# A change to a kernel

A Trainium2 kernel in raw Bass. Each change is traced through the code before it is run; then its result is given, and at the end why.

## The inputs

From the reference program:

~~~python
D_MODEL = 2048
BATCH = 1
SEQ = 256
DEPTH = 2
N_MIXERS = 2
PLE_DIM = 256
D_FF = ((8 * D_MODEL // 3 + 255) // 256) * 256
EPS = 1e-6
GM_WIDTH = D_MODEL
GM_CHUNK = 128
GM_HEAD_DIM = 128
GM_HEADS = GM_WIDTH // GM_HEAD_DIM
S5_WIDTH = D_MODEL
S5_GROUP = 16
S5_GROUPS = S5_WIDTH // S5_GROUP
S5_STATE = 64
DT_MIN = 1e-3
DT_MAX = 1e-1
N_A = (DEPTH + 1) // 2
N_B = DEPTH // 2
kernel_name = "hybrid_gmlp_s5_interleaved_trunk"
~~~

The reference program's inputs, by name, type and shape:

~~~text
x: float32 [1, 256, 2048]
p: float32 [2, 1, 256, 256]
norm_mix: float32 [2, 2048]
norm_ffn: float32 [2, 2048]
norm_ple: float32 [2, 2048]
norm_final: float32 [2048]
gm_w_in: float32 [1, 2048, 4096]
gm_ln_g: float32 [1, 2048]
gm_ln_b: float32 [1, 2048]
gm_w_s: float32 [1, 16, 128, 128]
gm_b_s: float32 [1, 16, 128]
gm_w_out: float32 [1, 2048, 2048]
s5_w_in: float32 [1, 2048, 2048]
s5_a_re: float32 [1, 128, 64]
s5_a_im: float32 [1, 128, 64]
s5_log_dt: float32 [1, 128]
s5_b_re: float32 [1, 128, 64, 16]
s5_b_im: float32 [1, 128, 64, 16]
s5_c_re: float32 [1, 128, 16, 64]
s5_c_im: float32 [1, 128, 16, 64]
s5_d: float32 [1, 2048]
s5_w_out: float32 [1, 2048, 4096]
ffn_w1: float32 [2, 2048, 5632]
ffn_w3: float32 [2, 2048, 5632]
ffn_w2: float32 [2, 5632, 2048]
ple_w_gate: float32 [2, 2048, 2048]
ple_w_proj: float32 [2, 256, 2048]
~~~

## The kernel

This version passes the check below. Parts that the changes do not touch are left out, as marked.

~~~python
import math
from contextlib import ExitStack
import concourse.bass as bass
from concourse import mybir
F32 = mybir.dt.float32
F32R = mybir.dt.float32r
I32 = mybir.dt.int32
ACT = mybir.ActivationFunctionType
ALU = mybir.AluOpType
AX = mybir.AxisListType
P = 128
TOK = 256
D = 2048
KB = D // P
DFF = 5632
NW = 512
QB = NW // P
NT = D // NW
TK = 2
# ... lines 20 to 25 left out
CH = 16
ST = 64
T = 8
NC = TOK // T
PAIRS = GROUPS // 2
QP = 4
GB = 8
DUOS = KB // 2
DP = 2 * QP
STAGES = [("v", NT, 8), ("us", NT, 8), ("out0", NT, 8),
          ("up0a", 2 * FA, 8), ("dn0a", NT, 2 * FA), ("up0b", 2 * FB, 8), ("dn0b", NT, 2 * FB), ("gate0", NT, 9),
# ... lines 37 to 44 stand in the diff
        if name == "out1":
            order += [(name, n, j) for n, j in EARLY]
            order += [(name, n, j) for n in range(3, cols) for j in range(depth)]
        else:
            order += [(name, n, j) for n in range(cols) for j in range(depth)]
    return order
ORDER = plan()
TILES = len(ORDER)
INDEX = {key: t for t, key in enumerate(ORDER)}
DEPTH_OF = {name: depth for name, _, depth in STAGES}
def start(stage, n=0):
# ... lines 56 to 62 left out
COLUMNS = sorted(((end(s, n), s, n) for s, cols, _ in STAGES for n in range(cols)))
ACT_COUNT, Z_COUNT, X_COUNT = {}, {}, {}
for _, s_, n_ in COLUMNS:
    if not taken_by_dve(s_, n_):
        ACT_COUNT[s_, n_] = len(ACT_COUNT) + 1
    if s_ in ("us", "gate0", "gate1") or odd_up(s_, n_) or (s_ == "out1" and n_ % 2):
        Z_COUNT[s_, n_] = len(Z_COUNT) + 1
    if s_ in ("out0", "gate0", "gate1") or s_[:2] == "dn" or (s_ == "out1" and n_ % 2):
        X_COUNT[s_, n_] = len(X_COUNT) + 1
BANKS, OWNER = {}, {}
# ... lines 73 to 79 stand in the diff
            OWNER[c_] = (s_, n_)
TURN_OF = {key: c for c, key in OWNER.items()}
QUADS = [("x", n, n, 4 * n, 0, None, 4 + 2 * (n % 2)) for n in range(NT)]
def quads(stage, cols, block, row, after, per=1):
    for i, n in enumerate(cols):
        QUADS.append((stage, n, i, block + 4 * i, row, end(stage, n) + after, 4))
quads("us", range(NT), 16, None, 1)
quads("out0", range(NT), 0, 2, 1)
quads("up0a", range(1, 2 * FA, 2), 16, None, 1)
quads("up0b", range(1, 2 * FB, 2), 16, None, 1)
quads("dn0b", range(NT), 0, 4, 1)
quads("gate0", range(NT), 24, 1, 2)
quads("out1", range(1, 2 * NT, 2), 24, 3, 2)
quads("up1a", range(1, 2 * FA, 2), 0, None, 1)
quads("up1b", range(1, 2 * FB, 2), 0, None, 1)
quads("dn1b", range(NT), 24, 5, 1)
FIRST_Q = {}
# ... lines 97 to 104 stand in the diff
RMS = {"v": 0, "us": 0, "up0a": 1, "up0b": 1, "gate0": 2, "win": 3, "up1a": 4, "up1b": 4, "gate1": 5}
BUILD_A = [start("up0a", 2 * b) + 9 for b in range(FA)] + [start("dn0a", n) + 5 for n in range(NT)]
BUILD_A += [start("up0b", 2 * b) + 9 for b in range(FB)] + [start("dn0b") + 5]
BUILD_B = [t + 3 for t in BUILD_A]
CT_AT = [start("out0") + 12 + 4 * r for r in range(4)]
MIX_AT = [start("us", n) + 6 for n in range(NT)]
SET_AT = start("v", 1)
WT_AT = [start("v", 2) + 2, start("v", 2) + 6]
# ... lines 113 to 120 stand in the diff
class Chain:
    def __init__(self, eng, sem):
        self.eng, self.sem, self.n = eng, sem, 0
    def __call__(self, ins):
        ins.then_inc(self.sem, 1)
        self.n += 1
        self.eng.wait_ge(self.sem, self.n)
def trunk(nc, x, p, norm_mix, norm_ffn, norm_ple, norm_final, gm_w_in, gm_ln_g, gm_ln_b, gm_w_s, gm_b_s,
          gm_w_out, s5_w_in, s5_a_re, s5_a_im, s5_log_dt, s5_b_re, s5_b_im, s5_c_re, s5_c_im, s5_d,
          s5_w_out, ffn_w1, ffn_w3, ffn_w2, ple_w_gate, ple_w_proj, out):
    ctx = ExitStack()
    with ctx:
        def sem(name):
            return ctx.enter_context(nc.semaphore(name))
        KBYTE = 1024
        ARENA = 207 * KBYTE
# ... lines 137 to 139 left out
        def place(name, shape, dt=F32, at=None):
            size = 4
            for s in shape[1:]:
                size *= s
            if at is None:
                at = top[0]
                top[0] += (size + 31) // 32 * 32
                assert top[0] <= base + ARENA, name
            return nc.alloc_sbuf_tensor_at(name, shape, dt, offset=at)
        X = place("X", [P, 2, D])
        op_at = top[0]
        OP = place("OP", [P, 40, 2 * TOK], F32R)
        RAW = place("RAW", [P, RING, TK * NW])
        WHI = place("WHI", [P, RING, TK * NW], F32R)
        WLO = place("WLO", [P, RING, TK * NW], F32R)
        s_at = top[0]
        S = place("S", [P, 2, NW])
        Z = place("Z", [P, 2, NW])
        pt_at = top[0]
        PT = place("PT", [P, 2, 2 * TOK], F32R)
        IDENT = place("IDENT", [P, P])
        VEC = place("VEC", [P, 8, KB])
        RC = place("RC", [P, 7, 2])
        ROOT = place("ROOT", [P, 2])
        MS = place("MS", [P, 2])
        MSQ = place("MSQ", [P, 2])
        RHO = place("RHO", [P, PAIRS])
        STAT = place("STAT", [P, 2, 4 * 6])
        MV = place("MV", [P, 2, 2])
        LNR = place("LNR", [P, 2, 1])
        EPSB = place("EPSB", [P, 1])
        BSC = place("BSC", [P, HEADS])
        MASKC = place("MASKC", [P, CH])
        HALF = place("HALF", [P, 2])
        f_at = top[0]
        top[0] += 48 * KBYTE + 512
        assert top[0] <= base + ARENA, top[0] - base
        def f_view(name, shape, off, dt=F32):
# ... lines 178 to 180 left out
            assert off * KBYTE + size <= 48 * KBYTE + 512, name
            return place(name, shape, dt, at=f_at + int(off * KBYTE))
        def op_view(name, shape, off, dt=F32):
            return place(name, shape, dt, at=op_at + int(off * KBYTE))
# ... lines 185 to 194 left out
        LAMA = f_view("LAMA", [P, 2, PAIRS, T], 24)
        LAMD = f_view("LAMD", [P, 2, PAIRS, T], 28)
        PW = f_view("PW", [P, 18, PAIRS], 32)
        LP = f_view("LP", [P, 2, T + 1, PAIRS], 36.5)
# ... lines 199 to 203 left out
        ROT = op_view("ROT", [P, 2, PAIRS, NC], 64)
        CN = f_view("CN", [P, 2, KB, ST], 0)
        CT = f_view("CT", [P, 2, PAIRS, CH], 8)
        RA = f_view("RA", [P, 2, PAIRS // 2, NC // 2], 32)
        RB = f_view("RB", [P, 2, PAIRS // 2, NC // 2], 36)
        ROTP = f_view("ROTP", [P, 5, 2, PAIRS], 42)
        QT = f_view("QT", [P, QP, 2, CH, T], 16)
        DT = f_view("DT", [P, QP, 2, CH, T], 20)
        QS = f_view("QS", [P, QP, 2, P], 32)
        EXP = f_view("EXP", [P, T, CH, T], 36)
        TA = f_view("TA", [P, QP, CH, T], 40)
        TB = f_view("TB", [P, QP, CH, T], 42)
        BBAR = f_view("BBAR", [P, 2, QP, CH], 44)
        BB = f_view("BB", [P, 2, QP, 2 * CH], 44.5)
        DG = f_view("DG", [P, CH, T], 45.5)
        BRAW = f_view("BRAW", [P, 2, QP, CH], 46)
        TQ = [f_view(f"TQ{i}", [P, 2, QP, 2, P], 8 * i) for i in range(2)]
        TD = [f_view(f"TD{i}", [P, 2, QP, 2, P], 16 + 8 * i) for i in range(2)] + [op_view("TD2", [P, 2, QP, 2, P], 8)]
        TKK = [f_view(f"TK{i}", [P, 2, GB, P], 32 + 8 * i) for i in range(2)] + [op_view("TK2", [P, 2, GB, P], 16)]
        TE = [op_view(f"TE{i}", [P, 2, DP, NC], 32 + 2 * i) for i in range(2)]
        CA = op_view("CA", [P, 2, DP * NC], 36)
        CB = op_view("CB", [P, 2, DP * NC], 38)
        CV = op_view("CV", [P, 2, DP * NC], 40)
        SD = [op_view(f"SD{i}", [P, 2, DP, NC], 42 + 2 * i) for i in range(2)]
        RT = [op_view(f"RT{i}", [P, DP, NC], 46 + i) for i in range(2)]
        UC = place("UC", [P, QB, T, NC], at=pt_at)
        UP = [op_view(f"UP{i}", [P, QB, GB, NC], 24 + 4 * i) for i in range(2)]
        YP = place("YP", [P, DP, 2, NC], at=s_at)
        YG = place("YG", [P, 2, T, NC], at=s_at + 2 * KBYTE)
        VAL = f_view("VAL", [P, 2, NW], 0)
        GF = f_view("GF", [P, D], 0)
        ON = f_view("ON", [P, 2, D], 8)
        PS = ctx.enter_context(nc.psum_tensor("PS", [P, 8, NW], F32))
        tabq = nc.dram_tensor("tabq", (KB, P, QP * 2 * P), F32).ap()
        tabd = nc.dram_tensor("tabd", (KB, P, QP * 2 * P), F32).ap()
        tabk = nc.dram_tensor("tabk", (KB, P, T * P), F32).ap()
        tabe = nc.dram_tensor("tabe", (2, P, PAIRS * NC), F32).ap()
        ud = nc.dram_tensor("ud", (NT, QB, P, T * NC), F32).ap()
        yd = nc.dram_tensor("yd", (DUOS, 2 * GB, CH, T, NC), F32).ap()
        raw_in = [sem(f"raw_in{s}") for s in range(RING)]
        hi_ready = sem("hi_ready")
        lo_ready = sem("lo_ready")
        split_used = sem("split_used")
        act_took = sem("act_took")
# ... lines 248 to 251 left out
        operand_ready = sem("operand_ready")
# ... lines 253 to 296 left out
        exp_ready = sem("exp_ready")
        q_out = sem("q_out")
        d_out = sem("d_out")
        k_out = sem("k_out")
        tq_in = [sem(f"tq_in{i}") for i in range(2)]
        te_in = [sem(f"te_in{i}") for i in range(2)]
        td_in = [sem(f"td_in{i}") for i in range(3)]
        core_ready = sem("core_ready")
        rt_ready = sem("rt_ready")
# ... lines 306 to 312 stand in the diff
        sd_ready = sem("sd_ready")
        out_of = sem("out_of")
        yp_ready = sem("yp_ready")
        yd_in = sem("yd_in")
        yg_in = sem("yg_in")
        y_hi = sem("y_hi")
        y_ready = sem("y_ready")
        g_in = sem("g_in")
        xg_ready = sem("xg_ready")
        on_v = sem("on_v")
        on_s = sem("on_s")
        out_done = sem("out_done")
        block = ctx.enter_context(nc.Block())
        def acc(stage, n):
            b = BANKS[stage, n]
            return PS[:, b:b + 2, :]
        def weight_of(stage, n, j):
# ... lines 330 to 349 left out
        def _(sp):
# ... lines 351 to 375 left out
            for ri, cw in enumerate((s5_c_re, s5_c_im)):
                sp.dma_start(CN[:, ri, :, :], cw[0].rearrange("(b g) c s -> (g c) b s", g=GB)).then_inc(c_in, 16)
            def load_b(b):
                if b:
                    sp.wait_ge(b_used, b)
                for ri, bw in enumerate((s5_b_re, s5_b_im)):
                    sp.dma_start(BRAW[:, ri, :, :], bw[0].rearrange("(q g) s c -> (g s) q c", g=2)[:, QP * b:QP * b + QP, :]
# ... lines 383 to 385 left out
            for i in range(4):
# ... lines 387 to 389 left out
                ri, half = i // 2, i % 2
                size = PAIRS // 2 * NC
                sp.dma_start(tabe[ri, :, size * half:size * half + size],
                             ROT[:, ri, PAIRS // 2 * half:PAIRS // 2 * (half + 1), :].rearrange("p q k -> p (q k)")
# ... lines 394 to 412 left out
            def load_te(d):
                if d >= 2:
                    sp.wait_ge(sd_ready, d - 1)
                sp.dma_start(TE[d % 2][:, :, :, :].rearrange("p r q k -> p r (q k)"),
                             tabe.rearrange("r p n -> p r n")[:, :, DP * NC * d:DP * NC * (d + 1)]).then_inc(te_in[d % 2], 16)
            def load_td(d):
                if set_before(d) is not None:
                    sp.wait_ge(out_of, set_before(d) + 1)
                sp.dma_start(TD[DSET[d]][:, :, :, :, :].rearrange("p b q r n -> p b (q r n)"), duo(tabd, d)).then_inc(td_in[DSET[d]], 16)
            def load_tk(d):
                sp.dma_start(TKK[DSET[d]][:, :, :, :].rearrange("p b g n -> p (b g) n"),
                             tabk[2 * d:2 * d + 2].rearrange("b (g c) (j n) -> (c j) (b g) n", g=GB, j=T)).then_inc(td_in[DSET[d]], 16)
# ... lines 425 to 439 left out
            load_tq(1)
            loads_to(g0 + 23)
            load_te(1)
            loads_to(g0 + 26)
            load_td(1)
            loads_to(g0 + 29)
            load_tk(1)
            loads_to(W0 + 9)
            sp.wait_ge(split_used, W0)
# ... lines 449 to 480 stand in the diff
                    if g == INTO_AT[d - 2] - W0 + 12 + d % 2:
                        load_te(d)
                for d in range(3, DUOS):
                    if g == OUT_AT[set_before(d)] - W0 + 9:
# ... lines 485 to 495 stand in the diff
            sp.dma_start(GF[:, :], norm_final.unsqueeze(0).to_broadcast([P, D])).then_inc(g_in, 16)
            loads_to(TILES)
            rows = lambda th: out[0, P * th:P * th + P, :]
            sp.wait_ge(on_v, 1)
            sp.dma_start(rows(0)[:, 0:3 * NW], ON[:, 0, 0:3 * NW]).then_inc(out_done, 16)
            sp.wait_ge(on_s, 1)
            sp.dma_start(rows(1)[:, 0:3 * NW], ON[:, 1, 0:3 * NW]).then_inc(out_done, 16)
            sp.wait_ge(on_v, 2)
            sp.dma_start(out[0].rearrange("(h p) d -> p h d", p=P)[:, :, 3 * NW:], ON[:, :, 3 * NW:]).then_inc(out_done, 16)
            sp.wait_ge(out_done, 16 * 3)
        @block.gpsimd
        def _(pool):
# ... lines 508 to 533 left out
            for j in range(1, T):
                G_.tensor_copy(LAMA[:, :, :, j], LP[:, :, j, :])
            for j in range(T - 1):
                G_.tensor_copy(LAMD[:, :, :, j], LP[:, :, T - j, :])
            step(G_.tensor_copy(LAMD[:, :, :, T - 1], LP[:, :, 1, :]))
# ... lines 539 to 550 left out
            for m in range(5):
                n = 1 << m
                for h in range(2):
                    pairs = slice(size * h, size * h + size)
                    old = ROT[:, :, pairs, 0:n]
                    turn = lambda ri: ROTP[:, m, ri, pairs].unsqueeze(1).unsqueeze(3).to_broadcast([P, 2, size, n])
# ... lines 557 to 563 left out
            small = lambda i: TA[:, i, :, :].rearrange("p c j -> p (c j)")[:, 0:QP * CH].rearrange("p (q c) -> p q c", q=QP)
            shape = [P, QP, CH, T]
            for b in range(KB):
                pairs = slice(QP * b, QP * b + QP)
                fac = lambda ri: FAC[:, ri, pairs].unsqueeze(2).to_broadcast([P, QP, CH])
# ... lines 569 to 576 left out
                bbar = lambda ri: BBAR[:, ri, :, :].unsqueeze(3).to_broadcast(shape)
                down = lambda ri: LAMD[:, ri, pairs, :].unsqueeze(2).to_broadcast(shape)
# ... lines 579 to 592 left out
                G_.tensor_tensor(BB[:, :, :, :].rearrange("p r q (g c) -> p (r q) g c", g=2),
                                 BBAR[:, :, :, :].rearrange("p r q c -> p (r q) c").unsqueeze(2).to_broadcast([P, 2 * QP, 2, CH]),
                                 HALF[:, :].unsqueeze(1).unsqueeze(3).to_broadcast([P, 2 * QP, 2, CH]), ALU.mult)
# ... lines 596 to 598 left out
                c = lambda ri: CT[:, ri, pairs, :].unsqueeze(3).to_broadcast(shape)
                up = lambda ri: LAMA[:, ri, pairs, :].unsqueeze(2).to_broadcast(shape)
# ... lines 601 to 607 left out
            def decay(d):
                G_.tensor_copy(RT[d % 2][:, :, 1:NC],
                               RHO[:, DP * d:DP * d + DP].unsqueeze(2).to_broadcast([P, DP, NC - 1])).then_inc(rt_ready, 1)
            pool.wait_ge(split_used, end("dn0b", NT - 1))
            for i in range(2):
                G_.memset(RT[i][:, :, 0:1], 0.0)
                last = G_.memset(SD[i][:, :, :, 0:1], 0.0)
            last.then_inc(core_ready, 1)
            for d in range(DUOS):
# ... lines 617 to 625 left out
        def _(act):
            A_ = nc.scalar
            done = [0]
            def section():
# ... lines 630 to 636 left out
                A_.activation(WHI[:, t % RING, :], RAW[:, t % RING, :], ACT.Copy).then_inc(hi_ready, 1)
# ... lines 638 to 640 left out
            def high(q):
                _, n, _, block_, row, _, bank = QUADS[q]
                for h in range(2):
                    act.wait_ge(turned, 2 * q + h + 1)
                    if row is None:
                        A_.activation(OP[:, block_ + 2 * h:block_ + 2 * h + 2, 0:TOK],
                                      PS[:, bank + h, :].rearrange("p (k t) -> p k t", t=TOK), ACT.Copy).then_inc(operand_hi, 1)
                    else:
                        for m in range(2):
                            k = 4 * QUADS[q][2] + 2 * h + m
                            last = A_.activation(OP[:, block_ + 2 * h + m, 0:TOK], PS[:, bank + h, TOK * m:TOK * m + TOK],
                                                 ACT.Identity, scale=VEC[:, row, k:k + 1])
                        last.then_inc(operand_hi, 1)
            def quad_of(stage, n, hook):
                q = FIRST_Q[stage] + n
                until(QUADS[q][5] + 1)
                high(q)
            def take(stage, n, dst, func, scaled=True):
# ... lines 659 to 661 left out
                for th in range(2):
                    if scaled:
                        last = A_.activation(dst(th), acc(stage, n)[:, th, :], func, scale=RC[:, RMS[stage], th:th + 1])
                    else:
                        last = A_.activation(dst(th), acc(stage, n)[:, th, :], func)
                last.then_inc(act_took, 1)
            in_s = lambda th: S[:, th, :]
            in_z = lambda th: Z[:, th, :]
            def root(i):
                act.wait_ge(ms_ready, i + 1)
                A_.activation(ROOT[:, :], MS[:, :], ACT.Sqrt, bias=EPSB[:, 0:1]).then_inc(root_ready, 1)
# ... lines 673 to 678 left out
            A_.activation(VEC[:, :, :].rearrange("p v k -> p (v k)"), PS[:, 6, 0:P], ACT.Copy).then_inc(vec_ready, 1)
# ... lines 680 to 690 left out
            for n in range(NT):
                if n == 1:
                    until(SET_AT + 1)
                    act.wait_ge(set_done, 1)
                    A_.activation(SA[:, :, :], PS[:, 6, 0:3 * PAIRS].rearrange("p (v k) -> p v k", v=3), ACT.Copy)
                    A_.activation(BSC[:, :], PS[:, 6, 3 * PAIRS:3 * PAIRS + HEADS], ACT.Copy).then_inc(p_ready, 1)
                    act.wait_ge(p_turned, 1)
                    A_.activation(PT[:, :, 0:TOK], PS[:, 7, :].rearrange("p (k t) -> p k t", t=TOK), ACT.Copy).then_inc(pt_hi, 1)
                if n == 2:
                    for i in range(2):
                        until(WT_AT[i] + 1)
                        act.wait_ge(wt_done, i + 1)
                        A_.activation(WT[:, 8 * i:8 * i + 8, :].rearrange("p (b h) t -> p b (h t)", b=2),
                                      PS[:, 6:8, :], ACT.Copy).then_inc(wt_ready, 1)
                        if i == 0:
                            act.wait_ge(angle_ready, 1)
                            A_.activation(PW[:, 8:10, :], PW[:, 8:10, :], ACT.Sin).then_inc(sine_ready, 1)
                until(end("v", n))
                take("v", n, lambda th: V[:, th, NW * n:NW * n + NW], ACT.Gelu_apprx_tanh)
            for n in range(NT):
                if n == 0:
                    until(end("v", NT - 1) + 1)
                    act.wait_ge(ln_var, 1)
                    A_.activation(LNR[:, :, :], MV[:, :, 1:2], ACT.Sqrt, bias=EPSB[:, 0:1]).then_inc(ln_root, 1)
# ... lines 715 to 719 left out
            def turn_c(r):
                until(CT_AT[r] + 1)
                act.wait_ge(ct_done, r + 1)
                for ri in range(2):
                    last = A_.activation(CT[:, ri, 4 * QP * r:4 * QP * (r + 1), :].rearrange("p q c -> p (q c)"),
                                         PS[:, 6, 256 * ri:256 * ri + 256], ACT.Copy, scale=(-1.0 if ri else 1.0))
# ... lines 726 to 737 left out
            def tables(b):
# ... lines 739 to 742 left out
                A_.activation(QS[:, :, :, :].rearrange("p (h q) r n -> p h (q r n)", h=2), PS[:, 6:8, :], ACT.Copy).then_inc(qs_ready, 1)
# ... lines 744 to 747 left out
                taps = PS[:, 6, 0:P].rearrange("p (c d) -> p c d", d=T)
                for j in range(T):
                    last = A_.activation(EXP[:, j, :, j:T], taps[:, :, 0:T - j], ACT.Copy)
# ... lines 751 to 772 left out
                        quad_of(stage, n, 2)
                if last:
                    until(end(stage, NT - 1) + 5)
                    root(i)
            ups("up0a", FA, 0)
            for n in range(NT):
                tables(FA + n)
            ups("up0b", FB, FA + NT)
            tables(KB - 1)
# ... lines 782 to 811 stand in the diff
                if W0 + g == end("out1", 1):
                    take("out1", 1, in_s, ACT.Sigmoid, scaled=False)
                if W0 + g == end("out1", 2):
                    act.wait_ge(z_ready, Z_COUNT["out1", 1])
                    take("out1", 2, lambda th: VAL[:, th, :], ACT.Copy, scaled=False)
            quad_of("out1", 0, 2)
            for n in range(1, NT):
                if n > 1:
                    until(end("out1", 2 * n))
                    take("out1", 2 * n, lambda th: VAL[:, th, :], ACT.Copy, scaled=False)
                until(end("out1", 2 * n + 1))
                take("out1", 2 * n + 1, in_s, ACT.Sigmoid, scaled=False)
                quad_of("out1", n, 2)
            until(end("out1", 2 * NT - 1) + 5)
# ... lines 826 to 828 left out
            A_.activation(PT[:, :, 0:TOK], PS[:, 7, :].rearrange("p (k t) -> p k t", t=TOK), ACT.Copy).then_inc(pt_hi, 1)
# ... lines 830 to 836 left out
            A_.activation(ON[:, 1, 0:3 * NW], ON[:, 1, 0:3 * NW], ACT.Copy, scale=RC[:, 6, 1:2]).then_inc(on_s, 1)
        @block.vector
        def _(dve):
# ... lines 840 to 853 left out
            def low(q):
                _, n, _, block_, row, _, bank = QUADS[q]
                for h in range(2):
                    dve.wait_ge(operand_hi, 2 * q + h + 1)
                    if row is None:
                        blocks = slice(block_ + 2 * h, block_ + 2 * h + 2)
                        V_.tensor_tensor(OP[:, blocks, TOK:2 * TOK], PS[:, bank + h, :].rearrange("p (k t) -> p k t", t=TOK),
                                         OP[:, blocks, 0:TOK].bitcast(F32), ALU.subtract).then_inc(operand_ready, 1)
                    else:
                        for m in range(2):
                            k = 4 * QUADS[q][2] + 2 * h + m
                            b = block_ + 2 * h + m
                            last = V_.scalar_tensor_tensor(OP[:, b, TOK:2 * TOK], PS[:, bank + h, TOK * m:TOK * m + TOK],
                                                           VEC[:, row, k:k + 1], OP[:, b, 0:TOK].bitcast(F32),
                                                           ALU.mult, ALU.subtract)
                        last.then_inc(operand_ready, 1)
            def quad_of(stage, n, hook):
                q = FIRST_Q[stage] + n
                until(QUADS[q][5] + 2)
# ... lines 873 to 920 left out
            def v_stats(n):
                dve.wait_ge(act_took, ACT_COUNT["v", n])
# ... lines 923 to 933 left out
            V_.tensor_tensor(PT[:, :, TOK:2 * TOK], PS[:, 7, :].rearrange("p (k t) -> p k t", t=TOK),
# ... lines 935 to 1020 left out
            for n in (1, 2, 4):
                pause()
                last = lambda ri: LP[:, ri, n:n + 1, :].to_broadcast([P, n, PAIRS])
# ... lines 1024 to 1046 left out
            for n in range(NT):
# ... lines 1048 to 1050 left out
                dve.wait_ge(act_took, ACT_COUNT["us", n])
                dve.wait_ge(mixed, n + 1)
                for th in range(2):
                    for m in range(QB):
                        h = QB * n + m
                        c = slice(P * m, P * m + P)
                        last = V_.scalar_tensor_tensor(Z[:, th, c], PS[:, 6 + th, c], BSC[:, h:h + 1], S[:, th, c],
# ... lines 1058 to 1076 left out
            def ups(stage, pairs):
                i_rms = RMS[stage]
                dve.wait_ge(rc_ready, i_rms + 1)
                for i in range(pairs):
# ... lines 1081 to 1084 left out
                    dve.wait_ge(act_took, ACT_COUNT[stage, n - 1])
# ... lines 1086 to 1091 left out
            def gated(stage, n, other):
                dve.wait_ge(act_took, ACT_COUNT[stage, n])
                V_.tensor_tensor(Z[:, :, :], S[:, :, :], other, ALU.mult).then_inc(z_ready, 1)
                dve.wait_ge(z_ready, Z_COUNT[stage, n])
                c = n // 2 if stage == "out1" else n
# ... lines 1097 to 1101 left out
            def gates(stage, i):
                for n in range(NT):
                    until(end(stage, n))
                    gated(stage, n, PS[:, 6:8, :])
                    quad_of(stage, n, 2)
                moments()
                until(end(stage, NT - 1) + 7)
                reciprocal(i)
            ups("up0a", FA)
            for n in range(NT):
                add_acc("dn0a", n)
            ups("up0b", FB)
# ... lines 1114 to 1124 stand in the diff
                both = lambda x_: x_.unsqueeze(1).to_broadcast([P, 2, DP * NC])
                inc = PS[:, 4 + d % 2, :].rearrange("p (r n) -> p r n", r=2)
                dve.wait_ge(te_in[d % 2], 16 * (d // 2 + 1))
                dve.wait_ge(in_done, d + 1)
                V_.tensor_tensor(CA[:, :, :], inc, both(cos), ALU.mult)
                V_.tensor_tensor(CB[:, :, :], inc, both(sin), ALU.mult).then_inc(inc_free, 1)
                dve.wait_ge(inc_free, d + 1)
                V_.tensor_tensor(CV[:, 0, :], CA[:, 0, :], CB[:, 1, :], ALU.add)
                step(V_.tensor_tensor(CV[:, 1, :], CA[:, 1, :], CB[:, 0, :], ALU.subtract))
                dve.wait_ge(rt_ready, d + 1)
                for ri in range(2):
                    last = V_.tensor_tensor_scan(CB[:, ri, :], flat(RT[d % 2][:, :, :]), CV[:, ri, :], 0.0, ALU.mult, ALU.add)
                last.then_inc(rt_used, 1)
                dve.wait_ge(rt_used, d + 1)
                V_.tensor_tensor(CV[:, :, :], CB[:, :, :], both(cos), ALU.mult)
                step(V_.tensor_tensor(CA[:, :, :], CB[:, :, :], both(sin), ALU.mult))
                if d >= 2:
                    dve.wait_ge(out_of, d - 1)
                part = lambda x_, ri: x_[:, ri, :].rearrange("p (q k) -> p q k", k=NC)[:, :, 0:NC - 1]
                V_.tensor_tensor(SD[d % 2][:, 0, :, 1:NC], part(CV, 0), part(CA, 1), ALU.subtract)
                V_.tensor_tensor(SD[d % 2][:, 1, :, 1:NC], part(CV, 1), part(CA, 0), ALU.add).then_inc(sd_ready, 1)
                dve.wait_ge(sd_ready, d + 1)
            def y_low(d):
                dve.wait_ge(y_hi, d + 1)
                V_.tensor_tensor(OP[:, 2 * d:2 * d + 2, TOK:2 * TOK].rearrange("p b (k i) -> p b k i", i=T),
                                 YG[:, :, :, :].rearrange("p b i k -> p b k i"),
# ... lines 1151 to 1157 stand in the diff
                        u_chunks(n)
# ... lines 1159 to 1165 stand in the diff
            quad_of("out1", 0, 2)
            for n in range(1, NT):
                until(end("out1", 2 * n + 1))
                gated("out1", 2 * n + 1, VAL[:, :, :])
                quad_of("out1", n, 2)
            moments()
            until(end("out1", 2 * NT - 1) + 7)
            reciprocal(4)
            until(PT1_AT + 2)
            dve.wait_ge(pt_hi, 2)
            V_.tensor_tensor(PT[:, :, TOK:2 * TOK], PS[:, 7, :].rearrange("p (k t) -> p k t", t=TOK),
# ... lines 1177 to 1182 left out
            for n in range(NT):
                until(end("gate1", n))
                gated("gate1", n, PS[:, 6:8, :])
# ... lines 1186 to 1195 left out
        def _(pe):
            T_ = nc.tensor
            def tile(t, dst, block_, first, last_one):
                slot = t % RING
                pe.wait_ge(lo_ready, t + 1)
                for kk in range(TK):
                    f = slice(NW * kk, NW * kk + NW)
                    for th in range(2):
# ... lines 1204 to 1206 left out
                        T_.matmul(dst[:, th, :], hi, WHI[:, slot, f], start=begin, stop=False)
                        T_.matmul(dst[:, th, :], hi, WLO[:, slot, f], start=False, stop=False)
                        last = T_.matmul(dst[:, th, :], lo, WHI[:, slot, f], start=False, stop=finish)
                last.then_inc(split_used, 1)
            def OP_of(k):
                return PT[:, k - 100, :] if k >= 100 else OP[:, k, :]
            def turn(q):
                stage, n, i, _, row, _, bank = QUADS[q]
                if stage == "x":
                    pe.wait_ge(x_in[n], 16)
                    if n == 1:
                        pe.wait_ge(vec_ready, 1)
                    if n >= 2:
# ... lines 1220 to 1225 stand in the diff
                        pe.wait_ge(x_ready, X_COUNT[stage, n])
                for m in range(QB):
                    for th in range(2):
                        src = Z[:, th, P * m:P * m + P] if row is None else X[:, th, NW * i + P * m:NW * i + P * m + P]
                        at = TOK * (m % 2) + P * th
                        last = T_.transpose(PS[:, bank + m // 2, at:at + P], src, IDENT[:, :])
                    if m % 2:
                        last.then_inc(turned, 1)
            def free(stage, n):
# ... lines 1235 to 1238 left out
                if not taken_by_dve(s, m):
                    pe.wait_ge(act_took, ACT_COUNT[s, m])
                elif odd_up(s, m):
                    pe.wait_ge(z_ready, Z_COUNT[s, m])
                else:
                    pe.wait_ge(x_ready, X_COUNT[s, m])
            def set_up():
                pe.wait_ge(operand_ready, 8)
                pe.wait_ge(s5_in, 64)
                pe.wait_ge(ldt_spread, 1)
                for i in range(3):
                    T_.transpose(PS[:, 6, PAIRS * i:PAIRS * i + PAIRS], AN[:, i, :], IDENT[0:PAIRS, 0:PAIRS])
                T_.transpose(PS[:, 6, 3 * PAIRS:3 * PAIRS + HEADS], BS[:, :], IDENT[0:HEADS, 0:HEADS]).then_inc(set_done, 1)
# ... lines 1252 to 1258 stand in the diff
                        last = T_.transpose(PS[:, 7, at:at + P], PN[:, th, P * f:P * f + P], IDENT[:, :])
                last.then_inc(p_turned, 1)
            def turn_ws(i):
                if i == 0:
                    pe.wait_ge(ws_masked, 1)
                    pe.wait_ge(pt_ready, 1)
                    pe.wait_ge(p_ready, 1)
                else:
                    pe.wait_ge(wt_ready, i)
                for h in range(8):
                    last = T_.transpose(PS[:, 6 + h // 4, P * (h % 4):P * (h % 4) + P], WN[:, 8 * i + h, :], IDENT[:, :])
                last.then_inc(wt_done, 1)
            def mix(n):
# ... lines 1272 to 1276 left out
                for th in range(2):
                    for m in range(QB):
                        h = QB * n + m
                        last = T_.matmul(PS[:, 6 + th, P * m:P * m + P], WT[:, h, :], V[:, th, P * h:P * h + P], start=True, stop=True)
                last.then_inc(mixed, 1)
            def turn_c(r):
# ... lines 1283 to 1287 left out
                for ri in range(2):
                    for i in range(4):
                        for g in range(2):
                            at = 4 * QP * CH * ri + QP * CH * i
                            last = T_.matmul(PS[ST * g:ST * g + ST, 6, at:at + QP * CH], CN[:, ri, 4 * r + i, :],
# ... lines 1293 to 1295 left out
            def turn_tables(b):
# ... lines 1297 to 1301 left out
                for i in range(2 * QP):
                    last = T_.transpose(PS[:, 6 + i // 4, P * (i % 4):P * (i % 4) + P],
                                        QT[:, i // 2, i % 2, :, :].rearrange("p c j -> p (c j)"), IDENT[:, :])
                last.then_inc(qt_done, 1)
            def taps(b):
                pe.wait_ge(d_ready, b + 1)
                pe.wait_ge(qs_ready, b + 1)
                T_.matmul(PS[:, 6, 0:P], IDENT[:, :], DG[:, :, :].rearrange("p c j -> p (c j)"), start=True, stop=False)
                for k in range(QP):
                    for ri in range(2):
                        last = T_.matmul(PS[32 * k:32 * k + 32, 6, 0:P], BB[:, ri, k, :],
                                         DT[:, k, ri, :, :].rearrange("p c j -> p (c j)"), start=False, stop=(ri == 1))
# ... lines 1314 to 1317 left out
            def column(stage, n, other=None):
# ... lines 1319 to 1321 left out
                for j in range(depth):
                    t = INDEX[stage, n, j]
                    if stage[:4] == "gate":
                        if j == PROJ_AT:
# ... lines 1326 to 1329 left out
                            tile(t, PS[:, 6:8, :], 100, True, True)
# ... lines 1331 to 1335 left out
                    if n == 0:
                        pe.wait_ge(operand_ready, 2 * FIRST_Q[source] + k + 1)
# ... lines 1338 to 1343 left out
            T_.transpose(PS[:, 6, 0:P], NAT[:, :], IDENT[:, :]).then_inc(vec_turned, 1)
# ... lines 1345 to 1377 left out
            for n in range(NT):
                column("gate0", n)
            def turn_u(n):
                pe.wait_ge(act_took, ACT_COUNT["win", n])
                if n == 0:
                    pe.wait_ge(z_ready, Z_COUNT["gate0", NT - 1])
                else:
                    pe.wait_ge(yp_ready, 2 * n - 2)
                for m in range(QB):
# ... lines 1387 to 1393 stand in the diff
                pe.wait_ge(up_in[i], 16 * (n + 1))
                if d >= 2:
                    pe.wait_ge(inc_free, d - 1)
                for bl in range(2):
                    for q in range(QP):
                        for ri in range(2):
                            for g in range(2):
                                at = DP * NC * ri + NC * (QP * bl + q)
                                last = T_.matmul(PS[ST * g:ST * g + ST, 4 + i, at:at + NC], TQ[i][:, bl, q, ri, ST * g:ST * g + ST],
                                                 UP[n % 2][:, 2 * i + bl, 2 * q + g, :], start=True, stop=True)
                last.then_inc(in_done, 1)
            def out_of_states(d):
                n, i, tab = d // 2, d % 2, DSET[d]
                pe.wait_ge(td_in[tab], 32 * (DSET[:d].count(tab) + 1))
# ... lines 1408 to 1419 stand in the diff
                        for ri in range(2):
# ... lines 1421 to 1427 stand in the diff
                stage, n, j = ORDER[t]
# ... lines 1429 to 1435 stand in the diff
                    pe.wait_ge(y_ready, j + 1)
                tile(t, acc(stage, n), OPERAND[stage][0] + TK * j, j == 0, j == 7)
                if t in AFTER:
                    turn(AFTER[t])
                for m in range(NT):
                    if t == UT_AT[m]:
                        turn_u(m)
                for d in range(DUOS):
                    if t == INTO_AT[d]:
                        into_states(d)
                    if t == OUT_AT[d]:
                        out_of_states(d)
            for n in range(3, 2 * NT):
                free("out1", n)
                for j in range(8):
                    t = INDEX["out1", n, j]
                    tile(t, acc("out1", n), TK * j, j == 0, j == 7)
# ... lines 1453 to 1475 left out
~~~

## The check

Each version is built for the chip and then run in the instruction-level simulator with its race detector on. The run must end, and the outputs must be finite and agree with the reference within bounds. A version can fail by a data race, a semaphore race, a deadlock, NaN or inf, wrong values, a read of memory that it has not written, or a refusal by the build. The simulator fills memory that was never written with NaN and refuses most reads of bytes that still belong to an earlier tile. The race detector takes semaphore waits and drains, with what follows from them, as order. Queue order serves between TensorE's matmuls and transposes, except in the row-tile case below; on another engine it does not order a compute instruction's write after an earlier compute instruction's read, whatever the distance. It also counts as data races, when nothing orders them, two engines on one PSUM bank and 32-partition quadrant, reads included; two matmuls from different row tiles of one tiling mode into one bank and quadrant; and two Pool instructions in which different Q7 cores both read or both write the same 16 partitions, the cores being counted from each operand's start partition. A wait on an engine's compute instruction covers its earlier compute instructions. Most reads of SBUF or PSUM bytes last written under another tensor's name are refused, padding included.

## Change 1, to the kernel above

~~~diff
--- before.py
+++ after.py
@@ -37,8 +37,8 @@
           ("win", NT, 8), ("out1", 2 * NT, 8),
           ("up1a", 2 * FA, 8), ("dn1a", NT, 2 * FA), ("up1b", 2 * FB, 8), ("dn1b", NT, 2 * FB), ("gate1", NT, 9)]
 PROJ_AT = 4
-EARLY = [(n, j) for js in ((0, 1, 2, 3), (4, 5)) for n in (0, 1) for j in js]
-EARLY += [(2, j) for j in range(6)] + [(0, 6), (1, 6), (0, 7), (1, 7), (2, 6), (2, 7)]
+EARLY = [(n, j) for j in range(4) for n in (0, 1)] + [(2, j) for j in range(4)]
+EARLY += [(n, j) for j in range(4, 8) for n in (0, 1, 2)]
 def plan():
     order = []
     for name, cols, depth in STAGES:
@@ -73,7 +73,7 @@
 for s_, n_, j_ in ORDER:
     if j_ == 0:
         if (s_, n_) == ("out1", 2):
-            BANKS[s_, n_] = 4
+            BANKS[s_, n_] = 6
         else:
             c_ = len(OWNER)
             BANKS[s_, n_] = 2 * (c_ % 2)
@@ -97,8 +97,6 @@
 for i_, q_ in enumerate(QUADS):
     FIRST_Q.setdefault(q_[0], i_)
 AFTER = {q_[5]: i_ for i_, q_ in enumerate(QUADS) if q_[5] is not None}
-VAL1 = FIRST_Q["out1"]
-QUADS[VAL1] = QUADS[VAL1][:6] + (6,)
 OPERAND = {"v": (0, "x"), "us": (0, "x"), "out0": (16, "us"), "up0a": (0, "out0"), "dn0a": (16, "up0a"),
            "up0b": (0, "out0"), "dn0b": (16, "up0b"), "gate0": (0, "dn0b"), "win": (24, "gate0"), "out1": (0, None),
            "up1a": (24, "out1"), "dn1a": (0, "up1a"), "up1b": (24, "out1"), "dn1b": (0, "up1b"), "gate1": (24, "dn1b")}
@@ -113,8 +111,11 @@
 PT1_AT = start("up1a") + 5
 W0 = start("win")
 UT_AT = [W0 + 8 * n + 8 for n in range(NT)]
-INTO_AT = [W0 + 8 * (d // 2) + 15 + d % 2 for d in range(DUOS)]
-OUT_AT = [W0 + 8 * (d // 2) + 18 + 2 * (d % 2) for d in range(DUOS)]
+INTO_AT = [W0 + 8 * (d // 2) + 14 + d % 2 for d in range(DUOS)]
+OUT_AT = [W0 + 8 * (d // 2) + 17 + 2 * (d % 2) for d in range(DUOS - 2)] + [W0 + 42, W0 + 43]
+OUT_BANK = [6] * (DUOS - 2) + [4, 4]
+YG_AT = [t + 5 for t in OUT_AT]
+Y_AT = [t + 8 for t in OUT_AT]
 DSET = [0, 1, 2, 0, 1, 0, 1, 0]
 def set_before(d):
     return max((e for e in range(d) if DSET[e] == DSET[d]), default=None)
@@ -306,7 +307,7 @@
         rt_used = sem("rt_used")
         ut_done = sem("ut_done")
         uc_ready = sem("uc_ready")
-        ud_in = sem("ud_in")
+        ud_in = [sem(f"ud_in{h}") for h in range(2)]
         up_in = [sem(f"up_in{d}") for d in range(2)]
         in_done = sem("in_done")
         inc_free = sem("inc_free")
@@ -449,32 +450,8 @@
             load_td(2)
             loads_to(W0 + 12)
             load_tk(2)
-            def store_u(n):
-                sp.wait_ge(uc_ready, n + 1)
-                sp.dma_start(ud[n].rearrange("m p n -> p m n"), UC[:, :, :, :].rearrange("p m j k -> p m (j k)")).then_inc(ud_in, 16)
-            def spread_u(n, h):
-                sp.wait_ge(ud_in, 16 * (n + 1))
-                if n >= 2:
-                    sp.wait_ge(out_of, 2 * n - 2)
-                sp.dma_start(UP[n % 2][:, 2 * h:2 * h + 2, :, :].rearrange("p m g k -> p (m g) k"),
-                             ud[n, 2 * h:2 * h + 2].rearrange("m (g c) (j k) -> (c j) (m g) k", g=GB, j=T)).then_inc(up_in[h], 16)
-            def store_y(d):
-                sp.wait_ge(yp_ready, d + 1)
-                sp.dma_start(yd[d].rearrange("g c i k -> (c i) g k"), YP[:, :, :, :].rearrange("p q g k -> p (q g) k")).then_inc(yd_in, 16)
-            def gather_y(d):
-                sp.wait_ge(yd_in, 16 * (d + 1))
-                if d:
-                    sp.wait_ge(y_ready, d)
-                sp.dma_start(YG[:, :, :, :].rearrange("p b i k -> p b (i k)"),
-                             yd[d].rearrange("(b g) c i k -> (g c) b (i k)", b=2)).then_inc(yg_in, 16)
             for g in range(13, 62):
                 loads_to(W0 + g)
-                for n in range(NT):
-                    if g == 8 * n + 18:
-                        store_u(n)
-                    if g == 8 * n + 20:
-                        spread_u(n, 0)
-                        spread_u(n, 1)
                 for d in range(2, DUOS):
                     if g == INTO_AT[d - 2] - W0 + 9:
                         load_tq(d)
@@ -485,11 +462,6 @@
                         load_td(d)
                     if g == OUT_AT[set_before(d)] - W0 + 10:
                         load_tk(d)
-                for d in range(DUOS):
-                    if g == OUT_AT[d] - W0 + 9:
-                        store_y(d)
-                    if g == OUT_AT[d] - W0 + 10:
-                        gather_y(d)
             loads_to(start("up1a") + 4)
             sp.dma_start(PN[:, :, :], p[1, 0].rearrange("(h p) d -> p h d", p=P)).then_inc(p1_in, 16)
             loads_to(start("gate1") + 4)
@@ -782,30 +754,56 @@
             downs("dn0b", 2)
             gates("gate0", 3)
             act.wait_ge(core_ready, 1)
+            def store_u(n):
+                for h in range(2):
+                    act.wait_ge(uc_ready, 2 * n + h + 1)
+                    act.dma_start(ud[n, 2 * h:2 * h + 2].rearrange("m p n -> p m n"),
+                                  UC[:, 2 * h:2 * h + 2, :, :].rearrange("p m j k -> p m (j k)")).then_inc(ud_in[h], 16)
+            def spread_u(n):
+                if n >= 2:
+                    act.wait_ge(out_of, 2 * n - 2)
+                for h in range(2):
+                    act.wait_ge(ud_in[h], 16 * (n + 1))
+                    act.dma_start(UP[n % 2][:, 2 * h:2 * h + 2, :, :].rearrange("p m g k -> p (m g) k"),
+                                  ud[n, 2 * h:2 * h + 2].rearrange("m (g c) (j k) -> (c j) (m g) k", g=GB, j=T)).then_inc(up_in[h], 16)
             def take_y(d):
                 act.wait_ge(out_of, d + 1)
                 if d:
                     act.wait_ge(yd_in, 16 * d)
                 for g in range(2):
-                    last = A_.activation(YP[:, :, g, :], PS[:, 6 + g, 0:DP * NC].rearrange("p (q k) -> p q k", k=NC),
+                    last = A_.activation(YP[:, :, g, :], PS[:, OUT_BANK[d] + g, 0:DP * NC].rearrange("p (q k) -> p q k", k=NC),
                                          ACT.Gelu_apprx_tanh)
                 last.then_inc(yp_ready, 1)
+                act.wait_ge(yp_ready, d + 1)
+                act.dma_start(yd[d].rearrange("g c i k -> (c i) g k"), YP[:, :, :, :].rearrange("p q g k -> p (q g) k")).then_inc(yd_in, 16)
+            def gather_y(d):
+                act.wait_ge(yd_in, 16 * (d + 1))
+                if d:
+                    act.wait_ge(y_ready, d)
+                act.dma_start(YG[:, :, :, :].rearrange("p b i k -> p b (i k)"),
+                              yd[d].rearrange("(b g) c i k -> (g c) b (i k)", b=2)).then_inc(yg_in, 16)
             def y_high(d):
                 act.wait_ge(yg_in, 16 * (d + 1))
                 A_.activation(OP[:, 2 * d:2 * d + 2, 0:TOK].rearrange("p b (k i) -> p b k i", i=T),
                               YG[:, :, :, :].rearrange("p b i k -> p b k i"), ACT.Copy).then_inc(y_hi, 1)
-            for g in range(5, 60):
+            for g in range(5, 62):
                 until(W0 + g)
                 for n in range(NT):
                     if W0 + g == end("win", n):
                         if n:
-                            act.wait_ge(ut_done, n)
+                            act.wait_ge(ut_done, 2 * n)
                         take("win", n, in_z, ACT.Copy)
+                    if W0 + g == UT_AT[n] + 2:
+                        store_u(n)
+                    if W0 + g == UT_AT[n] + 4:
+                        spread_u(n)
                 for d in range(DUOS):
+                    if W0 + g == Y_AT[d]:
+                        y_high(d)
                     if W0 + g == OUT_AT[d] + 1:
                         take_y(d)
-                    if W0 + g == OUT_AT[d] + 4:
-                        y_high(d)
+                    if W0 + g == YG_AT[d]:
+                        gather_y(d)
                 if W0 + g == end("out1", 0):
                     act.wait_ge(in_done, DUOS)
                     take("out1", 0, lambda th: VAL[:, th, :], ACT.Copy, scaled=False)
@@ -1114,11 +1112,12 @@
             residuals("dn0b", 2)
             gates("gate0", 3)
             def u_chunks(n):
-                dve.wait_ge(ut_done, n + 1)
-                if n:
-                    dve.wait_ge(ud_in, 16 * n)
-                V_.tensor_copy(UC[:, :, :, :], PS[:, 6:8, :].rearrange("p b (h t) -> p (b h) t", h=2).rearrange(
-                    "p m (k j) -> p m j k", j=T)).then_inc(uc_ready, 1)
+                for h in range(2):
+                    dve.wait_ge(ut_done, 2 * n + h + 1)
+                    if n:
+                        dve.wait_ge(ud_in[h], 16 * n)
+                    V_.tensor_copy(UC[:, 2 * h:2 * h + 2, :, :], PS[:, 6 + h, :].rearrange("p (m k j) -> p m j k", m=2, j=T)
+                                   ).then_inc(uc_ready, 1)
             def scan(d):
                 flat = lambda x_: x_.rearrange("p q k -> p (q k)")
                 cos, sin = flat(TE[d % 2][:, 0, :, :]), flat(TE[d % 2][:, 1, :, :])
@@ -1151,7 +1150,7 @@
                                  OP[:, 2 * d:2 * d + 2, 0:TOK].bitcast(F32).rearrange("p b (k i) -> p b k i", i=T),
                                  ALU.subtract).then_inc(y_ready, 1)
             dve.wait_ge(core_ready, 1)
-            for g in range(7, 58):
+            for g in range(7, 62):
                 until(W0 + g)
                 for n in range(NT):
                     if W0 + g == UT_AT[n] + 1:
@@ -1159,7 +1158,7 @@
                 for d in range(DUOS):
                     if W0 + g == INTO_AT[d] + 1:
                         scan(d)
-                    if W0 + g == OUT_AT[d] + 5:
+                    if W0 + g == Y_AT[d] + 1:
                         y_low(d)
                 if W0 + g == end("out1", 1):
                     gated("out1", 1, VAL[:, :, :])
@@ -1220,6 +1219,8 @@
                         pe.wait_ge(operand_ready, 2 * (q - 1))
                 else:
                     pe.wait_ge(operand_ready, 2 * q)
+                    if stage == "out1":
+                        pe.wait_ge(yp_ready, DUOS)
                     if row is None:
                         pe.wait_ge(z_ready, Z_COUNT[stage, n])
                     else:
@@ -1252,7 +1253,7 @@
             def turn_p(layer):
                 pe.wait_ge(p1_in if layer else p_in, 16)
                 if layer:
-                    pe.wait_ge(operand_ready, 2 * (VAL1 + 1))
+                    pe.wait_ge(act_took, ACT_COUNT["out1", 2])
                 for f in range(2):
                     for th in range(2):
                         at = TOK * f + P * th
@@ -1387,7 +1388,8 @@
                     for th in range(2):
                         at = TOK * (m % 2) + P * th
                         last = T_.transpose(PS[:, 6 + m // 2, at:at + P], Z[:, th, P * m:P * m + P], IDENT[:, :])
-                last.then_inc(ut_done, 1)
+                    if m % 2:
+                        last.then_inc(ut_done, 1)
             def into_states(d):
                 n, i = d // 2, d % 2
                 pe.wait_ge(tq_in[i], 16 * (n + 1))
@@ -1408,12 +1410,15 @@
                 pe.wait_ge(sd_ready, d + 1)
                 if d:
                     pe.wait_ge(yp_ready, d)
-                pe.wait_ge(uc_ready, min(n + 2, NT))
+                pe.wait_ge(uc_ready, 2 * min(n + 2, NT))
+                if OUT_BANK[d] == 4:
+                    pe.wait_ge(inc_free, DUOS)
+                bank = OUT_BANK[d]
                 for bl in range(2):
                     for q in range(QP):
                         for g in range(2):
                             at = NC * (QP * bl + q)
-                            T_.matmul(PS[:, 6 + g, at:at + NC], TKK[tab][:, bl, 2 * q + g, :], UP[n % 2][:, 2 * i + bl, 2 * q + g, :],
+                            T_.matmul(PS[:, bank + g, at:at + NC], TKK[tab][:, bl, 2 * q + g, :], UP[n % 2][:, 2 * i + bl, 2 * q + g, :],
                                       start=(at == 0), stop=False, skip_group_check=True)
                 for bl in range(2):
                     for q in range(QP):
@@ -1421,7 +1426,7 @@
                             for g in range(2):
                                 at = NC * (QP * bl + q)
                                 half = slice(ST * g, ST * g + ST)
-                                last = T_.matmul(PS[:, 6 + g, at:at + NC], TD[tab][half, bl, q, ri, :], SD[i][half, ri, QP * bl + q, :],
+                                last = T_.matmul(PS[:, bank + g, at:at + NC], TD[tab][half, bl, q, ri, :], SD[i][half, ri, QP * bl + q, :],
                                                  start=False, stop=(ri == 1), skip_group_check=True)
                 last.then_inc(out_of, 1)
             for t in range(W0, INDEX["out1", 2, 7] + 1):
@@ -1429,7 +1434,7 @@
                 if j == 0:
                     free(stage, n)
                     if (stage, n) == ("out1", 2):
-                        pe.wait_ge(inc_free, DUOS)
+                        pe.wait_ge(yp_ready, DUOS - 2)
                 if n == 0 and stage == "win":
                     pe.wait_ge(operand_ready, 2 * FIRST_Q["gate0"] + j + 1)
                 if n == 0 and stage == "out1":
~~~

### Trace

1. Hunks in order.
   - EARLY: new interleave of out1 columns 0, 1, 2.
   - BANKS: ("out1", 2) moves from bank 4 to bank 6. The VAL1 override of the quad bank is removed.
   - INTO_AT and OUT_AT move. OUT_BANK, YG_AT and Y_AT are new.
   - `ud_in` becomes two semaphores.
   - SP loses store_u, spread_u, store_y, gather_y and their calls.
   - Act gains those DMAs. take_y reads `OUT_BANK[d] + g` and stores YP itself. The loop range grows, and y_high sits at Y_AT, gather_y at YG_AT.
   - DVE: u_chunks works by halves, and y_low sits at Y_AT + 1.
   - PE: turn gets a yp_ready wait, turn_p an act_took wait, and turn_u increments `ut_done` twice. out_of_states uses new banks and an inc_free wait, and the free wait of out1 column 2 changes.

2. EARLY by hand. There are 8 + 4 + 12 = 24 entries. Relative to W0, out1 starts at g = 32. Columns 0 and 1 alternate over 32..39, column 2 takes j = 0..3 at 40..43, then 44..55 cycle the columns over j = 4..7. Each (n, j) appears once. Last tiles are at 53, 54 and 55, so the column ends keep the order 0, 1, 2 and the COUNT tables stay consistent.

3. Positions.
   - INTO_AT: 14, 15, 22, 23, 30, 31, 38, 39.
   - OUT_AT: 17, 19, 25, 27, 33, 35, 42, 43.
   - YG_AT: 22, 24, 30, 32, 38, 40, 47, 48.
   - Y_AT: 25, 27, 33, 35, 41, 43, 50, 51.
   - UT_AT: 8, 16, 24, 32.

4. The u path, n = 0. PE turn_u(0) after tile 8 writes banks 6 and 7 and increments `ut_done` at m = 1 and m = 3, to 1 and 2. DVE at g = 9 waits `2 * n + h + 1`, so 1 and 2, and raises uc_ready to 1 and 2. Half h of UC covers blocks 2h, 2h+1, which is bank 6 + h, two blocks of 256 columns. The view `(m k j) -> p m j k` matches the destination. Could PE writing bank 7 meet DVE reading bank 6? They are different banks, so no collision.

5. The Act side of that path. At g = 10 store_u(0) waits uc_ready 1 and 2. At g = 12 spread_u(0) waits `ud_in[h]` at 16 and raises `up_in[h]`. PE into_states(0) at 14 waits up_in[0] at 16. The DRAM read of `ud` follows the store's full count, the order that the Trainium skill's DMA page requires. For n = 1, u_chunks waits `ud_in[h]` at 16 before overwriting UC, so one store per semaphore is in flight at a time. The take of win 1 waits `ut_done` at 2, the whole of turn_u(0). This path closes.

6. First out. PE out_of_states(0) after tile 17 waits uc_ready at 2 * min(2, 4) = 4, which is both halves of u_chunks(1). DVE does that at g = 17, after scans at 15 and 16. Banks 6 and 7 are therefore free of DVE reads. Act take_y(0) at g = 18 waits out_of 1, reads 6 and 7, raises yp_ready to 1, waits for it, and stores YP with yd_in to 16. PE out(1) at 19 waits yp_ready 1. take_y(1) at g = 20 waits yd_in 16 before rewriting YP. This closes.

7. The moved gather. Its lines on Act are `act.wait_ge(yd_in, 16 * (d + 1))` and, for d above 0, `act.wait_ge(y_ready, d)`. y_ready is raised by y_low only, on DVE, which starts with `dve.wait_ge(y_hi, d + 1)`. y_hi is raised by y_high(d), on Act. Does every y_high(d-1) come before gather_y(d) in Act's own program?
   - g = 22: gather_y(0), with no y_ready wait. It passes.
   - g = 24: YG_AT[1] = 24, so Act issues gather_y(1), which waits y_ready >= 1.
   - y_ready reaches 1 only from y_low(0), placed at DVE g = Y_AT[0] + 1 = 26, which waits y_hi >= 1.
   - y_hi reaches 1 only from y_high(0), placed at Act g = Y_AT[0] = 25.
   Act therefore stands at g = 24 on a wait whose increment needs its own instruction at g = 25.

8. Could another path release it? The Act loop is `for g in range(5, 62)`, and y_high is called only under `W0 + g == Y_AT[d]`. At g = 22, 23 and 24 no Y_AT matches. The three d branches share one g iteration, so their inner order does not help across iterations. y_ready starts at zero, and its one increment is the y_low line `.then_inc(y_ready, 1)`. PE only waits on it, with `pe.wait_ge(y_ready, j + 1)`. The wait sits on the Act instruction stream, so later Act instructions do not pass it. In the earlier version gather_y was issued by SP, so Act could reach y_high while SP stood on y_ready. Moving the wait onto Act closes the ring.

9. Even and later duos. gather_y(2) at 30 follows y_high(1) at 27 and is sound. gather_y(3) at 32 precedes y_high(2) at 33, gather_y(5) at 40 precedes y_high(4) at 41, and gather_y(7) at 48 precedes y_high(6) at 50. Every odd duo has the same inversion; d = 1 is met first.

10. What the others do meanwhile. PE goes on past tile 24, and out_of_states(2) after tile 25 waits yp_ready 2, which take_y(1) gave at 20. out_of_states(3) after tile 27 waits yp_ready 3, from take_y(2) at Act g = 26, which never comes. DVE stops at y_low(0), and PE stops by tile 27 at the latest. SP then runs out of ring slots.

11. Remaining places, briefly. out(6) and out(7) write banks 4 and 5 after `pe.wait_ge(inc_free, DUOS)`, which is scan(7)'s last read of its inc bank. scan(7) is at DVE g = 40, before PE needs it at 42. out1 column 2 enters banks 6 and 7 at tile 40 after `yp_ready` >= 6, so take_y(5) has left them. The quad for out1 column 0 goes to bank 4 after `yp_ready` >= DUOS, so take_y(7) has left it. turn_p(1) waits act_took for out1 column 2 before bank 7. No fault is found in these.

12. Weighing. The ring Act gather_y(1) -> DVE y_low(0) -> Act y_high(0) depends on program order and semaphore counts only, so it holds on every schedule. The accesses before g = 24 were traced to ordering waits. The forecast is that the run stops with Act at `act.wait_ge(y_ready, 1)`, and no output is completed.

Verdict before the run: it deadlocks (chance of passing: 2 in 100).

### Result

The version deadlocked.

~~~text
DeadlockException: Deadlock detected!
simulate(): machine quiescent with 43 timeline(s) still parked — deadlock:
  core 0 I-1170: parked on SemWait { wait: SyncWait { sync_type: semaphore, id: 105, ant_name: Some("lo_ready"), wait_mode: sem_ge_imm, wait_value: Some(424), wait_reg: None }, receive_overhead_ns: 0 }
  core 0 I-15199: parked on SemWait { wait: SyncWait { sync_type: semaphore, id: 175, ant_name: Some("uc_ready"), wait_mode: sem_ge_imm, wait_value: Some(6), wait_reg: None }, receive_overhead_ns: 29 }
  core 0 I-2642: parked on SemWait { wait: SyncWait { sync_type: semaphore, id: 173, ant_name: Some("rt_used"), wait_mode: sem_ge_imm, wait_value: Some(5), wait_reg: None }, receive_overhead_ns: 35 }
[cut]
~~~

## Trying a fix

Step 7 found this ring. With Act held at `gather_y(1)`, PE is parked after tile 25 in `out_of_states(2)` on `uc_ready` 6, earlier than step 10 put it. `lo_ready` 424 is likely SP's load wait and `rt_used` 5 Pool's; the cut hides Act and DVE.

~~~diff
--- before.py
+++ after.py
@@ -115,6 +115,6 @@
 OUT_AT = [W0 + 8 * (d // 2) + 17 + 2 * (d % 2) for d in range(DUOS - 2)] + [W0 + 42, W0 + 43]
 OUT_BANK = [6] * (DUOS - 2) + [4, 4]
-YG_AT = [t + 5 for t in OUT_AT]
-Y_AT = [t + 8 for t in OUT_AT]
+YG_AT = [W0 + 4 * d + 21 for d in range(DUOS)]
+Y_AT = [t + 2 for t in YG_AT]
 DSET = [0, 1, 2, 0, 1, 0, 1, 0]
 def set_before(d):
~~~

Gathers now stand at 21 + 4d, `y_high` at 23 + 4d, `y_low` at 24 + 4d, so each gather follows the previous duo's release, odd duos included. Every gather follows its `take_y`. `y_low(6)` moves from 51 to 48, before tile 50 needs it; `y_low(7)` at 52 precedes tile 53. The risk is a fault hidden behind the deadlock, in the bank moves or left-out waits; no semaphore wait or buffer changes. Chance of passing: 80 in 100.

The patched version passed the check.

The run confirms that the moved positions end the deadlock; the patched version was not run on a chip. The patch cures the fault: `y_high(d - 1)`, at 19 + 4d, now stands before `gather_y(d)`, at 21 + 4d, in Act's own program, and `y_low(d - 1)` stands at 20 + 4d on DVE, with every wait kept. Given up is one tile of distance between gather and `y_high`, now 2 instead of 3. The single YG still keeps gathers one at a time. The shift of `y_low(6)` was not tested alone.

## Why change 1 failed

An in-order engine cannot wait for a count that needs one of its own later instructions, even through another engine. The program order and the counts in the code decide this. A chip would hang too, since the Trainium skill's page on debugging hangs names unsatisfiable semaphore waits as a cause (not run).

The trace in hindsight. The forecast was right, and step 7 decided it, with step 8 closing other releases. Step 10 is false in two places, by the likely reading of the message. "DVE stops at y_low(0)": that call is at g = 26, but DVE had not finished `u_chunks(2)` at g = 25. "out_of_states(3) after tile 27 waits yp_ready 3": PE likely stands in `out_of_states(2)`, past its met wait on yp_ready 2, at the later wait on `2 * min(n + 2, NT)`, so `out_of_states(3)` is not reached. What holds DVE is not printed; likely it is its `until`, whose lines are left out and which would need a split that Act had not yet issued. The inversions at d = 3, 5 and 7 in step 9 and the bank checks of step 11 were not reached in the failing run. The patched version removes those inversions by position and passes with the bank moves in place.

To carry over. When a wait moves from one engine onto another, check for each trip that no count it awaits needs, directly or through other engines, an instruction placed later in that engine's own program.
